# Half-panel weight waits on the tensor engine, a later slot for the m1 transpose, and a re-timed sample cache chunk schedule

A Trainium2 kernel in raw Bass, reviewed for correctness before it was run.

## The reference

~~~python
import math, functools
import jax, jax.numpy as jnp
from jax import lax
import numpy as np
D_MODEL = 1024
BATCH = 1
SEQ = 512
DEPTH = 1
DEC_BATCH = 8
DEC_SEQ = 4
PAST_LEN = 1024
PAGE_SIZE = 128
D_A = D_MODEL // 2
G_A = 4
C_G = D_A // G_A
CHUNK = 128
HEAD_DIM = 64
H_G = 8
GROUPS = ((128, 1), (512, 4), (2048, 16))
N_GROUPS = 3
N_HEADS_B = H_G * N_GROUPS
D_QKV = N_HEADS_B * HEAD_DIM
D_B_OUT = H_G * HEAD_DIM
N_KEYS = 129
SUB_BLOCK = 128
ROT_DIM = HEAD_DIM // 4
ROPE_THETA = 500000.0
D_FF = 4 * D_MODEL
D_PLE = 256
D_IN = 2 * D_A + 3 * D_QKV + 2 * D_MODEL
EPS = 1e-6
NEG = -1e30
kernel_name = "gated_gmlp_dilated_attn_decoder_step"
def _rmsnorm(x, g):
    xf = x.astype(jnp.float32)
    y = xf * lax.rsqrt(jnp.mean(xf * xf, axis=-1, keepdims=True) + EPS) * g.astype(jnp.float32)
    return y.astype(x.dtype)
def _rotary(x, pos):
    half = ROT_DIM // 2
    inv = ROPE_THETA ** (-jnp.arange(half, dtype=jnp.float32) * 2.0 / ROT_DIM)
    ang = pos.astype(jnp.float32)[:, None] * inv[None, :]
    cos = jnp.cos(ang)[:, None, :]
    sin = jnp.sin(ang)[:, None, :]
    x1 = x[..., :half].astype(jnp.float32)
    x2 = x[..., half:ROT_DIM].astype(jnp.float32)
    rot = jnp.concatenate([x1 * cos - x2 * sin, x2 * cos + x1 * sin], axis=-1).astype(x.dtype)
    return jnp.concatenate([rot, x[..., ROT_DIM:]], axis=-1)
def _chunk_mix_prompt(u, v, w_s, b_s):
    B, S, _ = u.shape
    ws = jnp.tril(w_s.astype(jnp.float32))
    vc = v.astype(jnp.float32).reshape(B, S // CHUNK, CHUNK, G_A, C_G)
    mix = jnp.einsum('gts,bcsgd->bctgd', ws, vc) + b_s.astype(jnp.float32).T[None, None, :, :, None]
    return (u.astype(jnp.float32) * mix.reshape(B, S, D_A)).astype(u.dtype)
def _chunk_mix_sample(u, v, w_s, b_s):
    B, T, _ = u.shape
    ws = jnp.tril(w_s.astype(jnp.float32))[:, :T, :T]
    vc = v.astype(jnp.float32).reshape(B, T, G_A, C_G)
    mix = jnp.einsum('gts,bsgd->btgd', ws, vc) + b_s.astype(jnp.float32)[:, :T].T[None, :, :, None]
    return (u.astype(jnp.float32) * mix.reshape(B, T, D_A)).astype(u.dtype)
def _dilated_group_prompt(q, k, v, d):
    B, S, H, Dh = q.shape
    span = SUB_BLOCK * d
    L = -(-S // span) * span
    nb = L // span
    def to_blocks(t):
        t = jnp.pad(t.astype(jnp.float32), ((0, 0), (0, L - S), (0, 0), (0, 0)))
        t = t.reshape(B, L // d, d, H, Dh).transpose(0, 2, 1, 3, 4)
        return t.reshape(B, d, nb, SUB_BLOCK, H, Dh)
    def with_prev(t):
        prev = jnp.pad(t[:, :, :-1], ((0, 0), (0, 0), (1, 0), (0, 0), (0, 0), (0, 0)))
        return jnp.concatenate([prev, t], axis=3)
    qb = to_blocks(q)
    kk = with_prev(to_blocks(k))
    vv = with_prev(to_blocks(v))
    s = jnp.einsum('brnqhd,brnkhd->brnhqk', qb, kk) / math.sqrt(Dh)
    i = jnp.arange(SUB_BLOCK)[:, None]
    j = jnp.arange(2 * SUB_BLOCK)[None, :]
    rel = SUB_BLOCK + i - j
    band = (rel >= 0) & (rel <= N_KEYS - 1)
    exists = (jnp.arange(nb)[:, None, None] > 0) | (j >= SUB_BLOCK)[None]
    mask = (band[None] & exists)[None, None, :, None]
    s = jnp.where(mask, s, NEG)
    m = jnp.max(s, axis=-1, keepdims=True)
    e = jnp.exp(s - m)
    den = jnp.sum(e, axis=-1, keepdims=True)
    o = jnp.einsum('brnhqk,brnkhd->brnhqd', e, vv) / den
    lse = (m + jnp.log(den))[..., 0]
    o = o.transpose(0, 1, 2, 4, 3, 5).reshape(B, d, L // d, H, Dh)
    o = o.transpose(0, 2, 1, 3, 4).reshape(B, L, H, Dh)[:, :S]
    lse = lse.transpose(0, 1, 2, 4, 3).reshape(B, d, L // d, H)
    lse = lse.transpose(0, 2, 1, 3).reshape(B, L, H)[:, :S]
    return o, lse
def _dilated_group_sample(q, k, v, kv_buf, d):
    T = q.shape[1]
    Wb = kv_buf.shape[2]
    kk = jnp.concatenate([kv_buf[:, 0], k.astype(kv_buf.dtype)], axis=1)
    vv = jnp.concatenate([kv_buf[:, 1], v.astype(kv_buf.dtype)], axis=1)
    idx = Wb + jnp.arange(T)[:, None] - jnp.arange(N_KEYS)[None, :] * d
    valid = idx >= 0
    idx = jnp.maximum(idx, 0)
    kg = kk[:, idx].astype(jnp.float32)
    vg = vv[:, idx].astype(jnp.float32)
    s = jnp.einsum('bthd,btjhd->bhtj', q.astype(jnp.float32), kg) / math.sqrt(q.shape[-1])
    s = jnp.where(valid[None, None], s, NEG)
    m = jnp.max(s, axis=-1, keepdims=True)
    e = jnp.exp(s - m)
    den = jnp.sum(e, axis=-1, keepdims=True)
    o = jnp.einsum('bhtj,btjhd->bhtd', e, vg) / den
    lse = (m + jnp.log(den))[..., 0]
    new_buf = jnp.stack([kk[:, -Wb:], vv[:, -Wb:]], axis=1)
    return o.transpose(0, 2, 1, 3), lse.transpose(0, 2, 1), new_buf
def _combine(outs, lses, dtype):
    w = jax.nn.softmax(jnp.stack(lses, axis=0), axis=0)[..., None]
    o = jnp.sum(w * jnp.stack(outs, axis=0), axis=0)
    return o.reshape(*o.shape[:-2], D_B_OUT).astype(dtype)
def _dilated_prompt(q, k, v):
    S = q.shape[1]
    outs, lses, states = [], [], []
    for gi, (win, dil) in enumerate(GROUPS):
        sl = slice(gi * H_G, (gi + 1) * H_G)
        o, lse = _dilated_group_prompt(q[:, :, sl], k[:, :, sl], v[:, :, sl], dil)
        outs.append(o)
        lses.append(lse)
        wb = min(win, S)
        states.append(jnp.stack([k[:, S - wb:, sl], v[:, S - wb:, sl]], axis=1))
    return _combine(outs, lses, q.dtype), states
def _dilated_sample(q, k, v, bufs):
    outs, lses, states = [], [], []
    for gi, (win, dil) in enumerate(GROUPS):
        sl = slice(gi * H_G, (gi + 1) * H_G)
        o, lse, nb = _dilated_group_sample(q[:, :, sl], k[:, :, sl], v[:, :, sl], bufs[gi], dil)
        outs.append(o)
        lses.append(lse)
        states.append(nb)
    return _combine(outs, lses, q.dtype), states
def _layer(x, pe, pos, g_mix, w_in, g_v, w_s, b_s, g_q, g_k, w_oa, w_ob, w_o,
           g_ffn, w_ff1, w_ff2, g_ple, w_ple_gate, w_ple_proj, mix_a, mix_b):
    lead = x.shape[:-1]
    h = _rmsnorm(x, g_mix)
    z = h @ w_in
    cuts = [D_A, 2 * D_A, 2 * D_A + D_QKV, 2 * D_A + 2 * D_QKV, 2 * D_A + 3 * D_QKV,
            2 * D_A + 3 * D_QKV + D_MODEL]
    u, va, q, k, v, gate_a, gate_b = jnp.split(z, cuts, axis=-1)
    u = jax.nn.gelu(u)
    va = _rmsnorm(jax.nn.gelu(va), g_v)
    a = mix_a(u, va, w_s, b_s)
    q = _rotary(_rmsnorm(q.reshape(*lead, N_HEADS_B, HEAD_DIM), g_q), pos)
    k = _rotary(_rmsnorm(k.reshape(*lead, N_HEADS_B, HEAD_DIM), g_k), pos)
    v = v.reshape(*lead, N_HEADS_B, HEAD_DIM)
    b, kv_states = mix_b(q, k, v)
    merged = jax.nn.sigmoid(gate_a) * (a @ w_oa) + jax.nn.sigmoid(gate_b) * (b @ w_ob)
    x = x + merged @ w_o
    h2 = _rmsnorm(x, g_ffn)
    x = x + jnp.square(jax.nn.relu(h2 @ w_ff1)) @ w_ff2
    gate = jax.nn.sigmoid(_rmsnorm(x, g_ple) @ w_ple_gate)
    x = x + gate * (pe @ w_ple_proj)
    return x, kv_states, va
def setup_inputs(seed: int = 0) -> dict:
    key = jax.random.key(seed)
    ks = jax.random.split(key, 32)
    f32 = jnp.float32
    def nrm(k, shape, scale=1.0):
        return jax.random.normal(k, shape, f32) * scale
    def gain(k, shape):
        return 1.0 + 0.05 * jax.random.normal(k, shape, f32)
    out = {
        "x_prompt": nrm(ks[0], (BATCH, SEQ, D_MODEL)),
        "x_sample": nrm(ks[1], (DEC_BATCH, DEC_SEQ, D_MODEL)),
        "p_prompt": nrm(ks[2], (DEPTH, BATCH, SEQ, D_PLE)),
        "p_sample": nrm(ks[3], (DEPTH, DEC_BATCH, DEC_SEQ, D_PLE)),
        "cache_kv_w128": nrm(ks[4], (DEPTH, DEC_BATCH, 2, min(GROUPS[0][0], PAST_LEN), H_G, HEAD_DIM)),
        "cache_kv_w512": nrm(ks[5], (DEPTH, DEC_BATCH, 2, min(GROUPS[1][0], PAST_LEN), H_G, HEAD_DIM)),
        "cache_kv_w2048": nrm(ks[6], (DEPTH, DEC_BATCH, 2, min(GROUPS[2][0], PAST_LEN), H_G, HEAD_DIM)),
        "g_mix": gain(ks[7], (DEPTH, D_MODEL)),
        "w_in": nrm(ks[8], (DEPTH, D_MODEL, D_IN), D_MODEL ** -0.5),
        "g_v": gain(ks[9], (DEPTH, D_A)),
        "w_s": nrm(ks[10], (DEPTH, G_A, CHUNK, CHUNK), CHUNK ** -0.5),
        "b_s": 1.0 + 0.1 * nrm(ks[11], (DEPTH, G_A, CHUNK)),
        "g_q": gain(ks[12], (DEPTH, HEAD_DIM)),
        "g_k": gain(ks[13], (DEPTH, HEAD_DIM)),
        "w_oa": nrm(ks[14], (DEPTH, D_A, D_MODEL), D_A ** -0.5),
        "w_ob": nrm(ks[15], (DEPTH, D_B_OUT, D_MODEL), D_B_OUT ** -0.5),
        "w_o": nrm(ks[16], (DEPTH, D_MODEL, D_MODEL), D_MODEL ** -0.5),
        "g_ffn": gain(ks[17], (DEPTH, D_MODEL)),
        "w_ff1": nrm(ks[18], (DEPTH, D_MODEL, D_FF), D_MODEL ** -0.5),
        "w_ff2": nrm(ks[19], (DEPTH, D_FF, D_MODEL), D_FF ** -0.5),
        "g_ple": gain(ks[20], (DEPTH, D_MODEL)),
        "w_ple_gate": nrm(ks[21], (DEPTH, D_MODEL, D_MODEL), D_MODEL ** -0.5),
        "w_ple_proj": nrm(ks[22], (DEPTH, D_PLE, D_MODEL), D_PLE ** -0.5),
    }
    return out
def reference(x_prompt, x_sample, p_prompt, p_sample, cache_kv_w128, cache_kv_w512, cache_kv_w2048,
              g_mix, w_in, g_v, w_s, b_s, g_q, g_k, w_oa, w_ob, w_o,
              g_ffn, w_ff1, w_ff2, g_ple, w_ple_gate, w_ple_proj):
    S = x_prompt.shape[1]
    T = x_sample.shape[1]
    pos_p = jnp.arange(S, dtype=jnp.int32)
    pos_s = PAST_LEN + jnp.arange(T, dtype=jnp.int32)
    xp, xs = x_prompt, x_sample
    kvp = ([], [], [])
    kvs = ([], [], [])
    cvp, cvs = [], []
    for l in range(DEPTH):
        lw = (g_mix[l], w_in[l], g_v[l], w_s[l], b_s[l], g_q[l], g_k[l], w_oa[l], w_ob[l], w_o[l],
              g_ffn[l], w_ff1[l], w_ff2[l], g_ple[l], w_ple_gate[l], w_ple_proj[l])
        xp, st_p, va_p = _layer(xp, p_prompt[l], pos_p, *lw,
                                mix_a=_chunk_mix_prompt, mix_b=_dilated_prompt)
        bufs = (cache_kv_w128[l], cache_kv_w512[l], cache_kv_w2048[l])
        xs, st_s, va_s = _layer(xs, p_sample[l], pos_s, *lw,
                                mix_a=_chunk_mix_sample,
                                mix_b=functools.partial(_dilated_sample, bufs=bufs))
        for gi in range(N_GROUPS):
            kvp[gi].append(st_p[gi])
            kvs[gi].append(st_s[gi])
        cvp.append(va_p[:, S - CHUNK:])
        cvs.append(va_s)
    kv128_prompt = jnp.stack(kvp[0], axis=0)
    kv512_prompt = jnp.stack(kvp[1], axis=0)
    kv2048_prompt = jnp.stack(kvp[2], axis=0)
    kv128_sample = jnp.stack(kvs[0], axis=0)
    kv512_sample = jnp.stack(kvs[1], axis=0)
    kv2048_sample = jnp.stack(kvs[2], axis=0)
    chunk_v_prompt = jnp.stack(cvp, axis=0)
    chunk_v_sample = jnp.stack(cvs, axis=0)
    return (xp, xs, kv128_prompt, kv512_prompt, kv2048_prompt,
            kv128_sample, kv512_sample, kv2048_sample, chunk_v_prompt, chunk_v_sample)
_drawn_inputs = setup_inputs
def setup_inputs(seed=0):
    import zlib
    import numpy as np
    out = dict(_drawn_inputs(seed))
    spreads = {}
    factors = {'g_q': 8.0, 'g_ple': 23.658}
    for name, (base, spread) in spreads.items():
        noise = np.random.default_rng([zlib.crc32(name.encode()), seed]).standard_normal(out[name].shape)
        drawn = base * np.exp(spread * noise) if base else spread * noise
        out[name] = __import__('jax').numpy.asarray(drawn.astype(out[name].dtype))
    for name, factor in factors.items():
        out[name] = (out[name] * factor).astype(out[name].dtype)
    return out
~~~

## The kernel before

This version passed the check below.

Parts that the change does not touch are left out, as marked.

~~~python
import numpy as np
import concourse.bass as bass
from concourse import mybir
from contextlib import ExitStack
F32, F32R, BF16 = mybir.dt.float32, mybir.dt.float32r, mybir.dt.bfloat16
ALU, ACT, AX = mybir.AluOpType, mybir.ActivationFunctionType, mybir.AxisListType
D, SEQ, NB, T = 1024, 512, 8, 4
NS = NB * T
NT = SEQ + NS
HALF = NT // 2
H, HD, NG = 8, 64, 3
WIN = (128, 512, 1024)
QKV = H * NG * HD
DA, DPLE, DFF = 512, 256, 4096
KD = D // 128
HP = 2 * KD + 1
EPS, SCALE = 1e-6, HD ** -0.5
GELU_A, GELU_B = 0.044715, 0.7978845608028654
PANELS = []
for _g in range(NG):
    for _kind in ("q", "k", "v"):
        PANELS += [(_kind, _g, 0), (_kind, _g, 1)]
# ... lines 23 to 26 left out
P_FF = len(PANELS)
NATURAL = ("k", "q", "v", "va")
COLS = {"oa": 512, "ob": 512, "pj": 1024}
UNITS = []
# ... lines 31 to 33 left out
U_FF = len(UNITS)
NFF = 4
FF_PANELS, FF_UNITS = 8, 16
P_PG, U_PG = P_FF + NFF * FF_PANELS, U_FF + NFF * FF_UNITS
STAGED = [k not in ("v", "ga", "gb", "pj") for (_, k, _, _, _) in UNITS]
UNIT = {}
for _u, (_p, _kind, _g, _i, _s) in enumerate(UNITS):
    UNIT[_kind, _i * (COLS.get(_kind, 256) // 128) + _s if _kind not in NATURAL else (_g, _i, _s)] = _u
SQ_KINDS = ("k", "q", "va", "u")
# ... lines 43 to 52 left out
GELU = [u for u in range(U_FF) if UNITS[u][1] in ("va", "u")]
def zc(u):
    return sum(STAGED[:u + 1]) + max(0, u + 1 - U_FF)
def panel_end(p):
    if p < P_FF:
        return max(u for u in range(U_FF) if UNITS[u][0] == p) + 1
    return U_FF + 2 * (p - P_FF + 1)
def kqn(u):
# ... lines 61 to 66 left out
SEVENS = [p for p in range(P_FF, P_PG) if seven(p)]
ALL_PANELS = range(P_PG + 4)
SPLITS, PAIRS = [], []
# ... lines 70 to 72 left out
PRODUCTS = ("p1", "p2", "p5", "p6", "p4", "p3", "p7")
READY, PANEL_START, PAIR_FREE = {}, {}, {}
# ... lines 75 to 93 left out
def raw_before(p):
    return max((x for x in range(p) if raw_set(x) == raw_set(p)), default=None)
def raw_loads(p):
    return sum(raw_set(x) == raw_set(p) for x in range(p + 1))
def bank_pair(u):
    uu = (u - U_FF) % FF_UNITS
    p = P_FF + (u - U_FF) // 2
    if u >= U_PG or p < ff_panel(0, 2):
        return u % 2
    if seven(p):
        return (2 if (p - P_FF) % 2 == 0 else 0) + u % 2
    return (uu - 8 + 2) % 4
def pair_before(u):
    return max(x for x in range(U_FF - 2, u) if (bank_pair(x) if x >= U_FF else x % 2) == bank_pair(u)) if bank_pair(u) < 2 or any(
        bank_pair(x) == bank_pair(u) for x in range(U_FF, u)) else None
def late_split(s):
    _, kind, _, _, sub = UNITS[s]
    return sub == 0 and (kind in NATURAL or kind == "oa")
def stores_heads(u):
    _, kind, g, _, sub = UNITS[u]
    return sub == 2 or (kind == "k" and not (g == 0 and sub == 0))
PIECES = [(0, 2 * c + x, b) for c in range(H // 2) for b in range(2) for x in range(2)] + [(1, h, 0) for h in range(H)] + [(2, h, 0) for h in range(H)]
PIECE_SLOT = [18 + j for j in range(16)] + [36 + j for j in range(8)] + [54 + j for j in range(8)]
S_AT = {s: j for j, s in enumerate(PIECE_SLOT)}
def paired(j):
    return j < 30
def score_bank(j):
    return j % 2 if paired(j) else 0
NEXT_IN_BANK = {j: next((x for x in range(j + 1, len(PIECES)) if score_bank(x) == score_bank(j)), None) for j in range(len(PIECES))}
MASKED_BY_ACT = [x for x in NEXT_IN_BANK.values() if x is not None]
KEYS = (32, 32, 16)
CHUNKS = []
for _g in range(NG):
    for _kind in ("keys", "values"):
        CHUNKS += [(_kind, _g, _j, 2) for _j in range(0, KEYS[_g], 2)] + [(_kind, _g, KEYS[_g], 1)]
NCH = len(CHUNKS)
RING = 5
CHUNKS_IN_SLOT = ("000000000101202202102102102102213122102102102102112111"
                  "112103121010030112010100120313200000000000")
CHUNKS_AT = {_s: int(_n) for _s, _n in enumerate(CHUNKS_IN_SLOT)}
CH_SLOT = [_s for _s in sorted(CHUNKS_AT) for _ in range(CHUNKS_AT[_s])]
assert len(CH_SLOT) == NCH, (len(CH_SLOT), NCH)
CH_AT = {}
for _n, _s in enumerate(CH_SLOT):
    CH_AT.setdefault(_s, []).append(_n)
CH_FIRST = {(k, g): [c[:2] for c in CHUNKS].index((k, g)) for k in ("keys", "values") for g in range(NG)}
CH_LAST = {(k, g): max(n for n, c in enumerate(CHUNKS) if c[:2] == (k, g)) for k in ("keys", "values") for g in range(NG)}
KEYS_END = [CH_SLOT[CH_LAST["keys", g]] for g in range(NG)]
VALUES_END = CH_SLOT[CH_LAST["values", NG - 1]]
def kind_count(n):
    return sum(1 for c in CHUNKS[:n + 1] if c[0] == CHUNKS[n][0])
SLOTS = U_FF
COPY_AT = [s for s in range(0, 96, 3) if s not in (48, 51, 54, 57)] + [97, 99, 100, 102]
V_BACK = {35: (1, 0), 39: (1, 1), 53: (2, 0), 57: (2, 1)}
X_STEPS = {7: (2,), 11: (3,), 14: (4,)}
TJOBS = {}
TINDEX = {}
def _plan_tjobs():
    n = 0
    order = []
    for s in range(SLOTS):
        if s >= 2 and UNITS[s - 2][1] in ("k", "q") and UNITS[s - 2][4] < 2:
            order.append((s, ("qk", s - 2)))
        if s - 1 in S_AT:
            order.append((s, ("pt", S_AT[s - 1])))
        if s == 53:
            order.append((s, ("ws",)))
        if s == 65:
            order += [(s, ("mixs",))] + [(s, ("mix", g)) for g in range(4)]
        if s == KEYS_END[2] + 1:
            order.append((s, ("m1",)))
        if s == KEYS_END[2] + 3:
            order.append((s, ("m2",)))
# ... lines 167 to 186 left out
SJOBS = {}
SINDEX = {}
# ... lines 189 to 208 left out
STEPS = {s: small_steps(s) for s in range(SLOTS)}
def build(nc, t):
    ctx = ExitStack()
    with ctx:
        base = (nc.sbuf_base + 31) // 32 * 32
        A_H = 0
        A_W = A_H + 2 * KD * NT * 4
        A_C = A_W + 2 * 4096 + 4 * 8192
        A_QK = A_C + 4 * NT * 4
        A_QK1 = A_QK + KD * NT * 4
        A_V = A_QK1 + KD * NT * 4
        A_O = A_V + KD * NT * 4
        OB = 4 * H * 66 * 4
        A_F = A_O + 3 * OB
        A_X = A_O + KD * NT * 4
        A_R = A_F + 4096 + 8192
        A_S = A_R + RING * 4096
        ends = [0]
        def sb(name, shape, dt, at):
            size = int(np.prod(shape[1:])) * (2 if dt == BF16 else 4)
            ends[0] = max(ends[0], at + size)
            return nc.alloc_sbuf_tensor_at(name, shape, dt, offset=base + at)
        h_hi = sb("h_hi", [128, KD, NT], F32R, A_H)
        h_lo = sb("h_lo", [128, KD, NT], F32R, A_H + KD * NT * 4)
# ... lines 233 to 239 left out
        hs = [sb(f"hs{x}", [128, 4, 2 * NS], F32R, (A_QK, A_QK1)[x] + 8 * SEQ * 4) for x in range(2)]
        x2_hi = sb("x2_hi", [128, KD, NT], F32R, A_QK)
        x2_lo = sb("x2_lo", [128, KD, NT], F32R, A_V)
        va = sb("va", [128, 4, DA], F32, A_QK1)
        uT = sb("uT", [128, 4, NT], F32, A_QK1 + 4 * DA * 4)
        mA = sb("mA", [128, KD, NT], F32, A_QK1)
        proj = sb("proj", [128, KD, NT], F32, A_QK1)
        V = [sb(f"V{g}", [128, 4, H, HD + 1], F32, A_V + 4 * NT * 4 * g) for g in range(2)]
# ... lines 248 to 267 left out
        PT = sb("PT", [128, 2, 512], F32, A_F + 8192)
# ... lines 269 to 286 left out
        A_K = at
# ... lines 288 to 290 left out
        A_T, XB = A_X + KD * NT * 4, 4 * HALF * 4
# ... lines 292 to 319 left out
        def pb(name, shape):
            return ctx.enter_context(nc.psum_tensor(name, shape, F32))
# ... lines 322 to 325 left out
        def sem(name):
            return ctx.enter_context(nc.semaphore(name))
# ... lines 328 to 347 left out
        MERGED = {UNIT["ob", m]: m for m in range(KD)}
# ... lines 349 to 415 left out
        q_rows = nc.dram_tensor("q_rows", [NG, NS, 512], F32, kind="Internal").ap()
        V_STORES = [16, 16 * 4, 16 * 4]
# ... lines 418 to 420 left out
        FIN_STORES = [0, 0, 0]
# ... lines 422 to 445 left out
        def block_of(flat, m):
            return flat.rearrange("p (k n) -> p k n", k=4)[:, :, 128 * m:128 * m + 128]
        def banks(u):
            return (gm[:, 0:2], gm[:, 2:4], psT, psSO)[bank_pair(u)]
        block = ctx.enter_context(nc.Block())
        @block.sync
        def _(sp):
            def load_panel(p):
                q = raw_before(p)
                j = (p - P_FF) // FF_PANELS if P_FF <= p < P_PG else None
                for hh in range(2):
                    if q is not None:
                        sp.wait_ge(w_lo_done, SPLITS[q] + (4 - hh if seven(q) else hh + 1))
                    if raw_set(p) == 1 and raw_loads(p) == 1:
                        sp.wait_ge(unit_ready, PANEL_START[ff_panel(0, 2)])
# ... lines 461 to 541 left out
            for m0, m1 in ((0, 4), (4, 7), (7, 8)):
                cols = slice(128 * m0, 128 * m1)
                sp.wait_ge(y_nat, m1)
                sp.dma_start(t["y_sample"][:, cols], xs[:, cols]).then_inc(y_stored, 16)
                if m1 < KD:
                    sp.wait_ge(t_out, TINDEX[("y", m1 - 1)] + 1)
                    sp.dma_start(t["y_prompt"].rearrange("(b p) d -> p b d", p=128)[:, :, cols], xn[:, :, cols]).then_inc(y_stored, 16)
            sp.wait_ge(cache_copied, 16 * (64 + 32 + 16))
# ... lines 550 to 558 left out
        def _(act):
# ... lines 560 to 564 left out
            def split_hi(pp, r, free):
                for hh in range(2):
                    act.wait_ge(w_landed[0][hh], (pp + 1) * 16)
                    if hh == 0 and free is not None:
                        act.wait_ge(unit_ready, free)
                    nc.scalar.copy(w_hi[:, r, hh * 1024:(hh + 1) * 1024], w_raw[:, hh]).then_inc(w_hi_done, 1)
            def half_hi(pp, hh):
                act.wait_ge(w_landed[0][hh], (pp + 1) * 16)
                act.wait_ge(unit_ready, panel_end(pp - 2))
                nc.scalar.copy(w_hi[:, pp % 2, hh * 1024:(hh + 1) * 1024], w_raw[:, hh]).then_inc(w_hi_done, 1)
            def pair_hi(p, hh, n):
                act.wait_ge(unit_ready, PAIR_FREE[PAIRS[p] + n - 4])
                nc.scalar.copy(w_pair(w_hi, PAIRS[p] + n).rearrange("p (k n) -> p k n", k=4), raw(p, hh)).then_inc(w_hi_done, 1)
            def raw_hi(p, hh):
                act.wait_ge(w_landed[raw_set(p)][hh], raw_loads(p) * 16)
                pair_hi(p, hh, 0 if seven(p) else hh)
            def one_hi(p):
                n = SEVENS.index(p)
                act.wait_ge(w_landed[raw_set(p)][0], raw_loads(p) * 16)
                if n >= 2:
                    act.wait_ge(unit_ready, READY[SEVENS[n - 2], "p1"])
                nc.scalar.copy(w_one_hi[:, n % 2].rearrange("p (k n) -> p k n", k=4), raw(p, 0)[:, :, 0:128]).then_inc(w_hi_done, 1)
            def sums_hi(p, hh, n):
                act.wait_ge(w_summed, 4 * SEVENS.index(p) + 4)
# ... lines 589 to 600 left out
            def squares_hi(p, m):
                j, uu = divmod(2 * (p - P_FF) + m, FF_UNITS)
                act.wait_ge(z_used, j * FF_UNITS + zc(U_FF) + uu)
                nc.scalar.copy(x2_hi[:, uu], z[:, m]).then_inc(hid_hi, 1)
            def stage_slot(u):
                n = zc(u)
# ... lines 607 to 611 left out
                return (n - 1) % 2
            def square_heads(u, rows, at, src, heads, r):
                n = kqn(u)
                if n >= 4:
# ... lines 616 to 717 left out
            def gained_hi(n, m, zu):
                act.wait_ge(z_used, zu)
                if n == 1 and m == 0:
                    act.wait_ge(w_lo_done, SPLITS[ff_panel(NFF - 1, 5)] + 2)
                nc.scalar.activation(h_hi[:, m], xT[:, m], ACT.Copy, scale=gcol[:, n + 1, m:m + 1]).then_inc(h_hi_done, 1)
            def take_transposes(job):
# ... lines 724 to 764 left out
                elif kind == "sb":
                    v = src[:, 0:4 * NS].rearrange("p (c n) -> p c n", c=4)
                    nc.scalar.copy(x2_hi[:, 4:8, SEQ:NT], v).then_inc(ab_hi, 1)
                    nc.scalar.copy(sq[:, 0, 0:4 * NS], src[:, 0:4 * NS]).then_inc(t_out, 1)
                elif kind == "mix":
# ... lines 770 to 798 left out
            def take_output(j):
                g, hd, pair = PIECES[j]
                O = (O_blk, O1, O2)[g]
# ... lines 802 to 805 left out
                W = HD + 1
# ... lines 807 to 846 left out
            for s in range(SLOTS):
# ... lines 848 to 882 left out
                for job in SJOBS.get(s, []):
                    j = job[1]
                    g_, hd, pair = PIECES[j]
                    O = (O_blk, O1, O2)[g_]
# ... lines 887 to 924 left out
                if s == 65:
                    act.wait_ge(s_ready, SINDEX[("piece", 31)] + 1)
                    for g_ in range(4):
                        act.wait_ge(mix_done, g_ + 2)
                        nc.scalar.copy(x2_hi[:, g_], uT[:, g_]).then_inc(ab_hi, 1)
            def take_y(m):
                n = TINDEX[("y", m)]
# ... lines 932 to 939 left out
            def hidden_unit(j, uu):
# ... lines 941 to 943 left out
                r = (zc(U_FF) - 1 + uu) % 2
                nc.scalar.activation(z[:, r].rearrange("p (n c) -> p n c", n=2), banks(u)[:, :, 0:HALF], ACT.Relu).then_inc(unit_out, 1)
                act.wait_ge(unit_out, u + 1)
                nc.scalar.activation(x2_hi[:, uu], z[:, r], ACT.Square).then_inc(hid_hi, 1)
                if uu == 0:
                    act.wait_ge(n_sum, 2)
# ... lines 950 to 1020 left out
                        for half in range(2):
                            act.wait_ge(half_z, half + 1)
                            cols = slice(half * HALF, (half + 1) * HALF)
                            nc.scalar.activation(z[:, r, cols], z[:, r, cols], ACT.Tanh, scale=0.5).then_inc(gate_tanh, 1)
                    else:
                        act.wait_ge(unit_out, u + 1)
                        nc.scalar.activation(z[:, r], z[:, r], ACT.Tanh, scale=0.5).then_inc(gate_tanh, 1)
                    if m >= 1:
                        take_y(m - 1)
            take_y(KD - 1)
        @block.tensor
        def _(pe):
            def small_step(s, n):
                kind, what = STEPS[s][n]
                if kind == "transposes":
                    transposes(what)
                elif kind == "scores":
                    scores(what)
                else:
                    values(what)
            def between(u, g, groups):
                if u == 0 and g in X_STEPS:
                    for a in X_STEPS[g]:
                        x_transposes(a)
                if u == U_FF and g == 1:
                    norm_spread(0)
                if u == U_PG and g == 4:
                    norm_sum(1)
                if u == U_PG + 1 and g == 2:
                    norm_spread(1)
                if 0 < u < SLOTS and u != UNIT["wo", 0]:
                    n_steps = len(STEPS[u - 1])
                    for n in range(n_steps):
                        if max(1, (n + 1) * groups // (n_steps + 1)) == g + 1:
                            small_step(u - 1, n)
            def natural_unit(u):
                p, kind, g, i, sub = UNITS[u]
                r, n = p % 2, 256
                if u >= 3:
                    pe.wait_ge(unit_out, u - 2)
                for x in range(2 if sub < 2 else 1):
                    if u < 2:
                        pe.wait_ge(h_lo_done, 4 * u + 2 * x + 2)
                    for k in range(KD):
                        if sub < 2:
                            tile = slice(128 * (2 * sub + x), 128 * (2 * sub + x) + 128)
                            lh, ll = h_hi[:, k, tile], h_lo[:, k, tile]
                            out = gm[:, u % 3, n * x:n * x + n]
                        wh, wl = w_hi[:, r, k * n:k * n + n], w_lo[:, r, k * n:k * n + n]
                        if sub < 2:
                            nc.tensor.matmul(out, lh, wh, start=k == 0, stop=False)
                            nc.tensor.matmul(out, ll, wh, start=False, stop=False)
                            last = nc.tensor.matmul(out, lh, wl, start=False, stop=k == KD - 1)
                        else:
                            if u == 2:
                                pe.wait_ge(h_lo_done, KD + 1)
                            both, out = hs[k // 4][:, k % 4], gm[0:2 * NS, u % 3, 0:n]
                            nc.tensor.matmul(out, both, wh, start=k == 0, stop=False)
                            last = nc.tensor.matmul(out, both, wl, start=False, stop=k == KD - 1)
                        if x * KD + k < (2 if sub < 2 else 1) * KD - 1:
                            between(u, x * KD + k, (2 if sub < 2 else 1) * KD)
                last.then_inc(unit_ready, 1)
                return last
            def block_unit(r, n, c0, nk, pair, rh, rl, k0=0, wait_k=None, u=0):
                for k in range(nk):
                    if wait_k is not None:
                        pe.wait_ge(*wait_k(k))
                    wh = w_hi[:, r, k * n + c0:k * n + c0 + 128]
                    wl = w_lo[:, r, k * n + c0:k * n + c0 + 128]
                    for w, x, first, end in ((wh, rh, k == 0, False), (wh, rl, False, False), (wl, rh, False, k == nk - 1)):
                        for half in range(2):
                            last = nc.tensor.matmul(pair[:, half, 0:HALF], w, x[:, k0 + k, half * HALF:(half + 1) * HALF],
                                                    start=first, stop=end)
                    if k < nk - 1:
                        between(u, k, nk)
                last.then_inc(unit_ready, 1)
                return last
            def unit_by_halves(r, pair):
                for half in range(2):
                    for k in range(KD):
                        wh, wl = [x[:, r, k * 256 + 128:k * 256 + 256] for x in (w_hi, w_lo)]
                        for w, x, first, end in ((wh, h_hi, k == 0, False), (wh, h_lo, False, False), (wl, h_hi, False, k == KD - 1)):
                            last = nc.tensor.matmul(pair[:, half, 0:HALF], w, x[:, k, half * HALF:(half + 1) * HALF], start=first, stop=end)
                    last.then_inc(half_ready, 1)
            def unit(u):
                p, kind, g, i, sub = UNITS[u]
                if sub == 0:
                    pe.wait_ge(w_hi_done, 2 * (p + 1))
                    pe.wait_ge(w_lo_done, 2 * (p + 1))
                if kind in NATURAL:
                    last = natural_unit(u)
                else:
                    b2 = gm[:, 2 * (u % 2):2 * (u % 2) + 2]
                    pe.wait_ge(unit_out, u if UNITS[u - 1][1] in NATURAL and (u - 1) % 3 // 2 == u % 2 else u - 1)
                    n = COLS.get(kind, 256)
                    r = p % 2
                    if kind in ("u", "ga", "gb"):
                        last = block_unit(r, n, 128 * sub, KD, b2, h_hi, h_lo, u=u)
                    elif kind in ("oa", "ob"):
                        k0 = 0 if kind == "oa" else 4
                        wk = (lambda k: (ab_lo, k + 1)) if u == UNIT["oa", 0] else None
                        if wk is None:
                            pe.wait_ge(ab_lo, 4 if kind == "oa" else 9)
                        last = block_unit(r, n, 128 * sub, 4, b2, x2_hi, x2_lo, k0, wk, u)
                    elif kind == "wo":
                        wk = (lambda k: (h_lo_done, KD + 1 + k + 1)) if (i, sub) == (0, 0) else None
                        last = block_unit(r, n, 128 * sub, KD, b2, h_hi, h_lo, 0, wk, u)
                    elif kind == "pj":
                        pe.wait_ge(h_lo_done, HP + 3)
                        last = block_unit(r, n, 128 * sub, 2, b2, pT_hi, pT_lo)
            def t_bank(job):
                n = TINDEX[job]
                if n >= 2:
                    pe.wait_ge(t_out, n - 1)
                return psT[:, n % 2]
            def x_transposes(a):
                pe.wait_ge(x_scaled, a + 1)
                if a == 3:
                    pe.wait_ge(h_lo_done, 2)
                if a == 4:
                    pe.wait_ge(h_lo_done, 4)
                    for k in range(KD):
# ... lines 1143 to 1150 left out
            def transposes(job):
# ... lines 1152 to 1187 left out
                elif kind == "ws":
                    pe.wait_ge(ws_done, 1)
                    for g in range(4):
                        last = tr(out[:, 128 * g:128 * g + 128], ws_tril[:, g], ident[:])
                elif kind == "m1":
                    pe.wait_ge(smp_masked, NG)
                    last = tr(out[0:H, 0:128], sm[:, 0], ident[:])
# ... lines 1195 to 1222 left out
            def scores(job):
# ... lines 1224 to 1236 left out
                else:
                    blocks = []
                    for x in range(2):
                        for y in range(2):
                            b = 2 * pair + x
                            if b - 1 + y >= 0:
                                blocks.append((256 * x + 128 * y, slice(128 * b, 128 * b + 128), slice(128 * (b - 1 + y), 128 * (b + y))))
                for at, qs, ks in blocks:
                    for jj in both:
                        hd = PIECES[jj][1]
# ... lines 1247 to 1251 left out
            def values(j):
# ... lines 1253 to 1260 left out
                W = HD + 1
# ... lines 1262 to 1304 left out
            for s in range(SLOTS):
                if s == UNIT["wo", 0]:
                    for n in range(len(STEPS[s - 1])):
                        small_step(s - 1, n)
                unit(s)
                if s == UNIT["pj", 3]:
                    norm_sum(0)
            def weights_in(p):
                pe.wait_ge(w_hi_done, SPLITS[p] + 2)
                pe.wait_ge(w_lo_done, SPLITS[p] + 2)
                return PAIRS[p] // 2 % 2
            def pair_free(u):
# ... lines 1317 to 1324 left out
            def seven_products(p):
                n, u, s = SEVENS.index(p), U_FF + 2 * (p - P_FF), PAIRS[p]
                (A, C), (Dd, B) = (banks(u)[:, 0], banks(u)[:, 1]), (banks(u + 1)[:, 0], banks(u + 1)[:, 1])
                one = [x[:, n % 2].rearrange("p (k n) -> p k n", k=4) for x in (w_one_hi, w_one_lo)]
                bd, yu, wv = [[[block_of(w_pair(x, s + y), m) for x in (w_hi, w_lo)] for m in range(2)] for y in range(3)]
                first, second = slice(0, HALF), slice(HALF, NT)
                x11, x21, x22 = [[x[:, k:k + 4, cols] for x in (h_hi, h_lo)] for k, cols in ((0, first), (4, first), (4, second))]
                t1, t2, t3, t4 = [[xc_hi[x], xc_lo[x]] for x in range(4)]
                pe.wait_ge(w_lo_done, SPLITS[p] + 1)
                pair_free(u + 1)
                product(p, "p1", B, one, x11, True)
                pe.wait_ge(w_lo_done, SPLITS[p] + 2)
                pair_free(u)
                product(p, "p2", A, bd[0], x21, True)
                pe.wait_ge(w_lo_done, SPLITS[p] + 3)
                if n == 0:
                    pe.wait_ge(xc_lo_done, 4)
                product(p, "p5", C, yu[1], t1, True)
                pe.wait_ge(w_lo_done, SPLITS[p] + 4)
                pe.wait_ge(part_out, 4 * n + 1)
                product(p, "p6", B, wv[0], t2, False)
# ... lines 1346 to 1350 left out
            def early_and_late(p, early):
                j, u = (p - P_FF) // FF_PANELS, U_FF + 2 * (p - P_FF)
                r = PAIRS[p] // 2 % 2
                for k0, k1 in ((0, early), (early, KD)):
                    for sub in range(2):
                        if k0 == 0:
                            pair_free(u + sub)
                        for k in range(k0, k1):
                            if sub == 0:
                                if k % 4 == 0:
                                    pe.wait_ge(w_lo_done, SPLITS[p] + k // 4 + 1)
                                pe.wait_ge(hid_lo, j * KD + (k + 1))
                            wh, wl = [x[:, r, k * 256 + 128 * sub:k * 256 + 128 * sub + 128] for x in (w_hi, w_lo)]
                            for w, x, first, end in ((wh, x2_hi, k == 0, False), (wh, x2_lo, False, False), (wl, x2_hi, False, k == KD - 1)):
                                for half in range(2):
                                    last = nc.tensor.matmul(banks(u + sub)[:, half, 0:HALF], w, x[:, k, half * HALF:(half + 1) * HALF],
                                                            start=first, stop=end, skip_group_check=True)
                        if k1 == KD:
                            last.then_inc(unit_ready, 1)
            def hidden_panel(p):
                if seven(p):
                    seven_products(p)
                    return
                j, q = divmod(p - P_FF, FF_PANELS)
                if q == 4:
                    early_and_late(p, 6)
                    return
                r = weights_in(p)
                for sub in range(2):
                    uu = 2 * q + sub
                    u = U_FF + j * FF_UNITS + uu
                    pair_free(u)
                    if q < 4:
                        wk = (lambda k: (h_lo_done, HP + 3 + k + 1)) if uu == 0 else None
                        block_unit(r, 256, 128 * sub, KD, banks(u), h_hi, h_lo, 0, wk, u)
                    else:
                        block_unit(r, 256, 128 * sub, KD, banks(u), x2_hi, x2_lo)
            for p in range(P_FF, P_PG):
                hidden_panel(p)
            for i in range(4):
                r = weights_in(P_PG + i)
                for sub in range(2):
                    u = U_PG + 2 * i + sub
                    m = 2 * i + sub
                    pair_free(u)
                    wk = (lambda k: (h_lo_done, HP + 3 + KD + k + 1)) if m == 0 else None
                    if m == KD - 1:
                        unit_by_halves(r, banks(u))
                    else:
                        block_unit(r, 256, 128 * sub, KD, banks(u), h_hi, h_lo, 0, wk, u)
                    if m >= 1:
                        y_transposes(m - 1)
            y_transposes(KD - 1)
        @block.vector
        def _(dve):
            steps = [0]
            vec = nc.vector
            def link(ins):
                steps[0] += 1
                ins.then_inc(dve_step, 1)
                dve.wait_ge(dve_step, steps[0])
            def split_lo(pp, r):
                for hh in range(2):
                    dve.wait_ge(w_hi_done, pp * 2 + (hh + 1))
                    cols = slice(hh * 1024, hh * 1024 + 1024)
                    vec.tensor_tensor(w_lo[:, r, cols], w_raw[:, hh], w_hi[:, r, cols].bitcast(F32),
                                      ALU.subtract).then_inc(w_lo_done, 1)
            def half_lo(pp, hh):
                cols = slice(hh * 1024, hh * 1024 + 1024)
                dve.wait_ge(w_hi_done, pp * 2 + (hh + 1))
                vec.tensor_tensor(w_lo[:, pp % 2, cols], w_raw[:, hh], w_hi[:, pp % 2, cols].bitcast(F32),
                                  ALU.subtract).then_inc(w_lo_done, 1)
            def pair_lo(p, hh, n):
                x = PAIRS[p] + n
                dve.wait_ge(w_hi_done, SPLITS[p] + ((2, 3, 4)[n] if seven(p) else n + 1))
                vec.tensor_tensor(w_pair(w_lo, x).rearrange("p (k n) -> p k n", k=4), raw(p, hh),
                                  w_pair(w_hi, x).rearrange("p (k n) -> p k n", k=4).bitcast(F32), ALU.subtract).then_inc(w_lo_done, 1)
            def one_lo(p):
                n = SEVENS.index(p)
                dve.wait_ge(w_hi_done, SPLITS[p] + 1)
                vec.tensor_tensor(w_one_lo[:, n % 2].rearrange("p (k n) -> p k n", k=4), raw(p, 0)[:, :, 0:128],
                                  w_one_hi[:, n % 2].rearrange("p (k n) -> p k n", k=4).bitcast(F32), ALU.subtract).then_inc(w_lo_done, 1)
            def add_blocks(p, n):
                top, low = [[raw(p, hh)[:, :, 128 * m:128 * m + 128] for m in range(2)] for hh in range(2)]
                out, other = ((low[1], top[1]), (top[1], top[0]), (top[0], low[1]), (low[0], top[0]))[n]
                if n == 0:
                    dve.wait_ge(w_lo_done, SPLITS[p] + 2)
                else:
                    dve.wait_ge(w_summed, 4 * SEVENS.index(p) + n)
                vec.tensor_tensor(out, out, other, ALU.add).then_inc(w_summed, 1)
            def add_parts(p, m):
# ... lines 1442 to 1448 left out
                else:
                    dve.wait_ge(z_used, j * FF_UNITS + zc(U_FF) - 1)
                vec.tensor_tensor(z[:, m].rearrange("p (n c) -> p n c", n=2), banks(u)[:, :, 0:HALF],
                                  sq[:, m].rearrange("p (n c) -> p n c", n=2), ALU.add).then_inc(unit_out, 1)
            def square_parts(p, m):
                dve.wait_ge(unit_out, U_FF + 2 * (p - P_FF) + m + 1)
                vec.scalar_tensor_tensor(out=z[:, m], in0=z[:, m], scalar=0.0, in1=z[:, m], op0=(ALU.max, ALU.min)[m],
                                         op1=ALU.mult).then_inc(z_used, 1)
            def squares_lo(p, m):
                j, uu = divmod(2 * (p - P_FF) + m, FF_UNITS)
                dve.wait_ge(z_used, j * FF_UNITS + (zc(U_FF) + uu))
                dve.wait_ge(hid_hi, j * KD + (uu + 1))
                vec.tensor_tensor(x2_lo[:, uu], z[:, m], x2_hi[:, uu].bitcast(F32), ALU.subtract).then_inc(hid_lo, 1)
            def combine(n):
                first, second = slice(0, HALF), slice(HALF, NT)
# ... lines 1464 to 1486 left out
            def rotate_heads(u):
# ... lines 1488 to 1494 left out
                if n >= 3:
# ... lines 1496 to 1498 left out
                    if fin_count(n - 3):
                        dve.wait_ge(fin_stored[n % 3], fin_count(n - 3))
                f, at = heads_of(u), heads_rows(u)
                gain = (gq_b if qk == "q" else gk_b)[0:rows]
                vec.tensor_tensor(f.rearrange("p (h d) -> p h d", d=HD), z[0:rows, r, 0:256 * nt].rearrange("p (h d) -> p h d", d=HD),
# ... lines 1504 to 1506 left out
                t0 = 2 * sub if sub < 2 else 4
                cos = bc(cs[at, t0:t0 + nt, 0], 2, 4)
                sn = bc(cs[at, t0:t0 + nt, 1], 2, 4)
                a = rot[at, 0:4 * nt].rearrange("p (t h) d -> p t h d", t=nt)
                b = rot2[at, 0:4 * nt].rearrange("p (t h) d -> p t h d", t=nt)
                vec.tensor_tensor(a, fv[:, :, :, 0:16], cos, ALU.mult)
                halves = "p t h (x d) -> p t h x d"
# ... lines 1514 to 1557 left out
            def take_scores(job):
# ... lines 1559 to 1561 left out
                O = (O_blk, O1, O2)[g]
# ... lines 1563 to 1567 left out
                else:
                    m, sv = O[:, 2 * pair:2 * pair + 2, hd, 65], s_bank(j).rearrange("p (a n) -> p a n", a=2)
                vec.tensor_reduce(m, sv, AX.X, ALU.max, negate=True).then_inc(max_ready, 1)
            def heads(ap):
                return ap.rearrange("p x (h d) -> p x h d", d=HD)
# ... lines 1573 to 1647 left out
            def low_gates():
                wait_values(dve, 2)
                for gg in range(4):
                    dve.wait_ge(ab_hi, gg + 1)
                    dve.wait_ge(mix_done, gg + 2)
                    vec.tensor_tensor(x2_lo[:, gg], uT[:, gg], x2_hi[:, gg].bitcast(F32), ALU.subtract).then_inc(ab_lo, 1)
            def scale_tile(a):
                rows = 128 if a < 4 else NS
# ... lines 1656 to 1681 left out
            for s in range(SLOTS):
# ... lines 1683 to 1725 left out
                if s == 72:
                    dve.wait_ge(al_exp, 1)
                    dve.wait_ge(o_moved, 256)
                    W = HD + 1
# ... lines 1730 to 1747 left out
                if s == KEYS_END[2] + 2:
                    dve.wait_ge(t_out, TINDEX[("m1",)] + 1)
                    link(vec.tensor_reduce(mm[:].rearrange("p (b t) -> p b t", t=T), mt.rearrange("p (b c t) -> p b t c", b=NB, c=4),
                                           AX.X, ALU.max))
# ... lines 1752 to 1767 left out
                if s == VALUES_END + 3:
                    dve.wait_ge(t_out, TINDEX[("sb",)] + 1)
                    vec.tensor_tensor(x2_lo[:, 4:8, SEQ:NT], sq[:, 0, 0:4 * NS].rearrange("p (c n) -> p c n", c=4),
                                      x2_hi[:, 4:8, SEQ:NT].bitcast(F32), ALU.subtract).then_inc(ab_lo, 1)
                if kind in NATURAL and sub == 2:
                    join_samples(s)
# ... lines 1774 to 1837 left out
            def hidden_unit(j, uu):
                dve.wait_ge(z_used, j * FF_UNITS + (zc(U_FF) + uu))
                dve.wait_ge(hid_hi, j * KD + (uu + 1))
                vec.tensor_tensor(x2_lo[:, uu], sqf[:, uu % 2], x2_hi[:, uu].bitcast(F32), ALU.subtract).then_inc(hid_lo, 1)
            def hidden_panel(p):
                j, q = divmod(p - P_FF, FF_PANELS)
# ... lines 1844 to 1921 left out
            def finish_half(half):
# ... lines 1923 to 1925 left out
                dve.wait_ge(half_ready, half + 1)
                vec.tensor_tensor(z[:, r, cols], banks(u)[:, half, 0:HALF], rb[:, cols], ALU.mult).then_inc(half_z, 1)
                dve.wait_ge(gate_tanh, KD + half)
                link(vec.scalar_tensor_tensor(out=z[:, r, cols], in0=z[:, r, cols], scalar=1.0, in1=proj[:, m, cols], op0=ALU.add,
# ... lines 1930 to 1947 left out
        def _(pool):
# ... lines 1949 to 2001 left out
            for s in range(SLOTS):
# ... lines 2003 to 2009 left out
                if kind in ("k", "q"):
# ... lines 2011 to 2017 left out
                    link(gp.tensor_scalar(v, v, EPS, None, ALU.add))
                    gp.tensor_tensor(v, v, mhalf[at, 0:4 * nt], ALU.pow).then_inc(rstd_ready, 1)
                for n in range(RING, NCH):
                    if s == CH_SLOT[n - RING] + 1 and CHUNKS[n][1] == 2:
# ... lines 2022 to 2101 left out
_OUTS = [("y_prompt", (1, SEQ, D)), ("y_sample", (NB, T, D))] + \
# ... lines 2103 to 2105 left out
def kernel(**inputs):
# ... lines 2107 to 2110 left out
    for name, value in list(inputs.items()) + list(constants().items()):
        a = np.ascontiguousarray(value)
        arrays[f"in_{name}"] = a
        ap[name] = nc.dram_tensor(f"in_{name}", a.shape, mybir.dt.from_np(a.dtype), kind="ExternalInput").ap()
    for name, shape in _OUTS:
        ap[name] = nc.dram_tensor(f"out_{name}", shape, F32, kind="ExternalOutput").ap()
# ... lines 2117 to 2141 left out
~~~

## The change

The change lets the tensor engine start a weight panel as soon as the first half of its hi/lo split is ready. The per-panel wait in `unit` becomes `panel_split`, which is called inside the contraction loops and waits for each 1024-column half when the loop reaches it. The `m1` transpose moves to the last gap of its unit, so that the PE waits less on the masked sample scores. Two sample cache chunks around slots 57 to 59 are rebalanced to even out the load per slot.

~~~diff
--- before.py
+++ after.py
@@ -128,9 +128,9 @@
         CHUNKS += [(_kind, _g, _j, 2) for _j in range(0, KEYS[_g], 2)] + [(_kind, _g, KEYS[_g], 1)]
 NCH = len(CHUNKS)
 RING = 5
 CHUNKS_IN_SLOT = ("000000000101202202102102102102213122102102102102112111"
-                  "112103121010030112010100120313200000000000")
+                  "112022121010030112010100120313200000000000")
 CHUNKS_AT = {_s: int(_n) for _s, _n in enumerate(CHUNKS_IN_SLOT)}
 CH_SLOT = [_s for _s in sorted(CHUNKS_AT) for _ in range(CHUNKS_AT[_s])]
 assert len(CH_SLOT) == NCH, (len(CH_SLOT), NCH)
 CH_AT = {}
@@ -1050,10 +1050,15 @@
                     norm_spread(1)
                 if 0 < u < SLOTS and u != UNIT["wo", 0]:
                     n_steps = len(STEPS[u - 1])
                     for n in range(n_steps):
-                        if max(1, (n + 1) * groups // (n_steps + 1)) == g + 1:
+                        at = groups - 1 if STEPS[u - 1][n] == ("transposes", ("m1",)) else max(1, (n + 1) * groups // (n_steps + 1))
+                        if at == g + 1:
                             small_step(u - 1, n)
+            def panel_split(p, n, k):
+                if k * n % 1024 == 0:
+                    pe.wait_ge(w_hi_done, 2 * p + k * n // 1024 + 1)
+                    pe.wait_ge(w_lo_done, 2 * p + k * n // 1024 + 1)
             def natural_unit(u):
                 p, kind, g, i, sub = UNITS[u]
                 r, n = p % 2, 256
                 if u >= 3:
@@ -1061,8 +1066,10 @@
                 for x in range(2 if sub < 2 else 1):
                     if u < 2:
                         pe.wait_ge(h_lo_done, 4 * u + 2 * x + 2)
                     for k in range(KD):
+                        if sub == 0 and x == 0:
+                            panel_split(p, n, k)
                         if sub < 2:
                             tile = slice(128 * (2 * sub + x), 128 * (2 * sub + x) + 128)
                             lh, ll = h_hi[:, k, tile], h_lo[:, k, tile]
                             out = gm[:, u % 3, n * x:n * x + n]
@@ -1082,8 +1089,10 @@
                 last.then_inc(unit_ready, 1)
                 return last
             def block_unit(r, n, c0, nk, pair, rh, rl, k0=0, wait_k=None, u=0):
                 for k in range(nk):
+                    if u < U_FF and UNITS[u][4] == 0:
+                        panel_split(UNITS[u][0], n, k)
                     if wait_k is not None:
                         pe.wait_ge(*wait_k(k))
                     wh = w_hi[:, r, k * n + c0:k * n + c0 + 128]
                     wl = w_lo[:, r, k * n + c0:k * n + c0 + 128]
@@ -1103,11 +1112,8 @@
                             last = nc.tensor.matmul(pair[:, half, 0:HALF], w, x[:, k, half * HALF:(half + 1) * HALF], start=first, stop=end)
                     last.then_inc(half_ready, 1)
             def unit(u):
                 p, kind, g, i, sub = UNITS[u]
-                if sub == 0:
-                    pe.wait_ge(w_hi_done, 2 * (p + 1))
-                    pe.wait_ge(w_lo_done, 2 * (p + 1))
                 if kind in NATURAL:
                     last = natural_unit(u)
                 else:
                     b2 = gm[:, 2 * (u % 2):2 * (u % 2) + 2]
@@ -1383,9 +1389,9 @@
                     if q < 4:
                         wk = (lambda k: (h_lo_done, HP + 3 + k + 1)) if uu == 0 else None
                         block_unit(r, 256, 128 * sub, KD, banks(u), h_hi, h_lo, 0, wk, u)
                     else:
-                        block_unit(r, 256, 128 * sub, KD, banks(u), x2_hi, x2_lo)
+                        block_unit(r, 256, 128 * sub, KD, banks(u), x2_hi, x2_lo, u=u)
             for p in range(P_FF, P_PG):
                 hidden_panel(p)
             for i in range(4):
                 r = weights_in(P_PG + i)
~~~

## The check

The check is the build for the chip, then a run in the instruction-level simulator with its race detector on. The run must end, and the outputs must be finite and agree with the reference within bounds. The ways it can end:

A. it passes
B. a data race: two accesses to the same memory (SBUF, PSUM or DRAM) that nothing orders, a PSUM bank conflict among them
C. a semaphore race: a wait that different increments can meet, or an increment or clear that is not ordered with a wait and can change what the wait sees
D. deadlock or hang: instructions wait on each other for ever, whether the build finds the cycle, the simulator stops, or the run times out
E. NaN or inf turns up in an output or on the way
F. wrong values: finite, but they differ from the reference by more than the check allows
G. a read of memory that was never written or still holds another tile's data, or an access out of bounds
H. the build refuses the kernel: no space, an operand or instruction that the hardware rules do not allow, or a check of the builder such as low-precision accumulation
I. the chip stops the program with an error

## The review, before the run

**Chunk schedule.** The digits for slots 57–59 go from 1,0,3 to 0,2,2, so the total stays 86 = NCH and the assert holds.
- Only chunk 56 (57→58) and chunk 57 (59→58) move. Both belong to the group 1 values, chunks 51–67.
- `KEYS_END` for groups 1 and 2 stays 52 and 79, and `VALUES_END` stays 84, so the m1 and m2 slots do not move.
- Chunk order is unchanged, and ring reuse is derived from `CH_SLOT[n - RING]`. Chunk 57 needs chunk 52's slot, which is freed at slot 54. Safe.

**m1 placement.** The new `at = groups - 1` matches `g = groups - 2`, which is the last `between` call in both unit kinds, so the step is still issued exactly once. It stays in unit 81, and no new PE wait falls between the old and new points that could depend on m1's consumers. A later transpose in the same step list would be reordered. The visible piece, mix and m2 jobs are not in slot 80, though part of the plan is not shown.

**Half-panel arithmetic.** The splits write columns `hh*1024:(hh+1)*1024` and increment `w_hi_done` and `w_lo_done` once per half, in order.
- With n=256 the waits fall at k=0 and k=4, with n=512 at k=0 and k=2, and with n=1024 at k=0 and k=1. The targets are 2p+1 and 2p+2, which is correct.
- In `natural_unit` the waits sit in sub 0, x 0, and that loop covers all eight k before x 1 or a later sub runs. Safe.
- Raw buffer reloads wait on `w_lo_done`, and slot reuse waits on `unit_ready`. Neither relied on the removed PE wait.
- PE waits only move later, so no new cycle is visible.

**Who passes `u` to `block_unit`.** The new guard is `if u < U_FF and UNITS[u][4] == 0: panel_split(UNITS[u][0], n, k)`, and the parameter defaults to `u=0`.
- The u, ga, gb, oa, ob and wo calls pass `u`. The hidden x2 call is changed to pass `u=u`, and `weights_in` or `early_and_late` guards those panels.
- The pj call is still `block_unit(r, n, 128 * sub, 2, b2, pT_hi, pT_lo)`. All eight pj units therefore run with u=0, whose sub is 0, and call `panel_split(0, 1024, k)`. This waits for counts 1 and 2, which were met at panel 0.
- The old `pe.wait_ge(w_lo_done, 2 * (p + 1))` for the pj panel is gone, and nothing replaces it.

**What is left to order pj.** The remaining waits are `unit_out >= u - 1` and `h_lo_done >= HP + 3`.
- The pj panel reuses the hi/lo buffers of the panel two before it, so its split can begin only once that panel is consumed. If pj directly follows the four wo panels, that is during the last wo panel.
- For pj 0, `unit_out` reaches back to the staging of the wo unit before last. ACT performs that staging. It may cover the `w_hi` copies by ACT program order.
- It does not cover DVE's `w_lo` subtraction in the same slot. Of DVE's progress, that staging depends only on an older `z_used`.
- `h_lo_done` at HP+3 is DVE's pT split. It covers `w_lo` only if the hidden DVE loop places the last pT split after the pj panel split.
- Otherwise the PE read of `w_lo[:, r]`, as `wl`, is unordered with the DVE write. The engines run independent streams, so likely timing does not count as order.

In simulated time the split probably finishes during the last wo units. The values would then be right, and the fault would appear as a race report instead of wrong output.

**Least trust:** the pj call with its default `u`.

Chances: A 0.25, B 0.62, C 0.02, D 0.04, E 0.01, F 0.04, G 0.01, H 0.01, I 0.00.

Forecast: B

## The result

The version failed with a data race.

~~~text
RaceCondition: Single-core race (core 0)
READ(w_lo_53) without proper synchronization with prior op WRITE(w_lo_53) which is DVE instruction #626, but this READ is only synchronized with DVE instructions through #625.
Prior Instruction I-13437 : DVE TensorTensor wait:S[w_hi_done]>=77 out=[dt.float32r@w_lo_53_set:[[4096, 128], [1, 1024]]] in=[dt.float32@w_raw_51_set:[[2048, 128], [1, 1024]], dt.float32@w_hi_52_set:[[4096, 128], [1, 1024]]] op=AluOpType.subtract  update:S[w_lo_done]++1
Current Instruction I-8242 :  PE Matmult out=[dt.float32@gm_set:[[2048, 128], [1, 272]]] in=[dt.float32r@pT_hi_96_set:[[1088, 128], [1, 272]], dt.float32r@w_lo_53_set:[[4096, 128], [1, 128]]] start_tensor_calc=False stop_tensor_calc=False tile_size=(128, 128) tile_position=(0, 0) 
~~~

## The repair

A later version passed the same check. Against the failing version:

~~~diff
--- before.py
+++ after.py
@@ -1082,22 +1082,22 @@
                             if u == 2:
                                 pe.wait_ge(h_lo_done, KD + 1)
                             both, out = hs[k // 4][:, k % 4], gm[0:2 * NS, u % 3, 0:n]
                             nc.tensor.matmul(out, both, wh, start=k == 0, stop=False)
                             last = nc.tensor.matmul(out, both, wl, start=False, stop=k == KD - 1)
                         if x * KD + k < (2 if sub < 2 else 1) * KD - 1:
                             between(u, x * KD + k, (2 if sub < 2 else 1) * KD)
                 last.then_inc(unit_ready, 1)
                 return last
-            def block_unit(r, n, c0, nk, pair, rh, rl, k0=0, wait_k=None, u=0):
+            def block_unit(r, n, c0, nk, pair, rh, rl, k0=0, wait_k=None, u=0, split=None):
                 for k in range(nk):
-                    if u < U_FF and UNITS[u][4] == 0:
-                        panel_split(UNITS[u][0], n, k)
+                    if split is not None:
+                        panel_split(split, n, k)
                     if wait_k is not None:
                         pe.wait_ge(*wait_k(k))
                     wh = w_hi[:, r, k * n + c0:k * n + c0 + 128]
                     wl = w_lo[:, r, k * n + c0:k * n + c0 + 128]
                     for w, x, first, end in ((wh, rh, k == 0, False), (wh, rl, False, False), (wl, rh, False, k == nk - 1)):
                         for half in range(2):
                             last = nc.tensor.matmul(pair[:, half, 0:HALF], w, x[:, k0 + k, half * HALF:(half + 1) * HALF],
                                                     start=first, stop=end)
                     if k < nk - 1:
@@ -1114,32 +1114,33 @@
             def unit(u):
                 p, kind, g, i, sub = UNITS[u]
                 if kind in NATURAL:
                     last = natural_unit(u)
                 else:
                     b2 = gm[:, 2 * (u % 2):2 * (u % 2) + 2]
                     pe.wait_ge(unit_out, u if UNITS[u - 1][1] in NATURAL and (u - 1) % 3 // 2 == u % 2 else u - 1)
                     n = COLS.get(kind, 256)
                     r = p % 2
+                    split = p if sub == 0 else None
                     if kind in ("u", "ga", "gb"):
-                        last = block_unit(r, n, 128 * sub, KD, b2, h_hi, h_lo, u=u)
+                        last = block_unit(r, n, 128 * sub, KD, b2, h_hi, h_lo, u=u, split=split)
                     elif kind in ("oa", "ob"):
                         k0 = 0 if kind == "oa" else 4
                         wk = (lambda k: (ab_lo, k + 1)) if u == UNIT["oa", 0] else None
                         if wk is None:
                             pe.wait_ge(ab_lo, 4 if kind == "oa" else 9)
-                        last = block_unit(r, n, 128 * sub, 4, b2, x2_hi, x2_lo, k0, wk, u)
+                        last = block_unit(r, n, 128 * sub, 4, b2, x2_hi, x2_lo, k0, wk, u, split)
                     elif kind == "wo":
                         wk = (lambda k: (h_lo_done, KD + 1 + k + 1)) if (i, sub) == (0, 0) else None
-                        last = block_unit(r, n, 128 * sub, KD, b2, h_hi, h_lo, 0, wk, u)
+                        last = block_unit(r, n, 128 * sub, KD, b2, h_hi, h_lo, 0, wk, u, split)
                     elif kind == "pj":
                         pe.wait_ge(h_lo_done, HP + 3)
-                        last = block_unit(r, n, 128 * sub, 2, b2, pT_hi, pT_lo)
+                        last = block_unit(r, n, 128 * sub, 2, b2, pT_hi, pT_lo, split=split)
             def t_bank(job):
                 n = TINDEX[job]
                 if n >= 2:
                     pe.wait_ge(t_out, n - 1)
                 return psT[:, n % 2]
             def x_transposes(a):
                 pe.wait_ge(x_scaled, a + 1)
                 if a == 3:
                     pe.wait_ge(h_lo_done, 2)
@@ -1384,19 +1385,19 @@
                 r = weights_in(p)
                 for sub in range(2):
                     uu = 2 * q + sub
                     u = U_FF + j * FF_UNITS + uu
                     pair_free(u)
                     if q < 4:
                         wk = (lambda k: (h_lo_done, HP + 3 + k + 1)) if uu == 0 else None
                         block_unit(r, 256, 128 * sub, KD, banks(u), h_hi, h_lo, 0, wk, u)
                     else:
-                        block_unit(r, 256, 128 * sub, KD, banks(u), x2_hi, x2_lo, u=u)
+                        block_unit(r, 256, 128 * sub, KD, banks(u), x2_hi, x2_lo)
             for p in range(P_FF, P_PG):
                 hidden_panel(p)
             for i in range(4):
                 r = weights_in(P_PG + i)
                 for sub in range(2):
                     u = U_PG + 2 * i + sub
                     m = 2 * i + sub
                     pair_free(u)
                     wk = (lambda k: (h_lo_done, HP + 3 + KD + k + 1)) if m == 0 else None
~~~

## Which parts matter

Each of these was run through the same check:

- only the part of the repair at lines 1091 to 1094 (from `def block_unit(r, n, c0, nk, pair, rh, rl, k0=0, wait_k=None, u=0):`) of the failing version: failed with a data race, as before
- only the part of the repair at lines 1393 to 1393 (from `block_unit(r, 256, 128 * sub, KD, banks(u), x2_hi, x2_lo, u=u)`) of the failing version: failed with a data race, as before
- the repair without its part at lines 1130 to 1136 (from `last = block_unit(r, n, 128 * sub, 4, b2, x2_hi, x2_lo, k0, wk, u)`) of the failing version: failed with a data race, as before
- the repair without its part at lines 1393 to 1393 (from `block_unit(r, 256, 128 * sub, KD, banks(u), x2_hi, x2_lo, u=u)`) of the failing version: passed the check

## Why

**The fault.** The change deletes the per-panel wait from `unit`:

`pe.wait_ge(w_hi_done, 2 * (p + 1))`
`pe.wait_ge(w_lo_done, 2 * (p + 1))`

Its replacement inside `block_unit` chooses the panel from the argument `u`:

`if u < U_FF and UNITS[u][4] == 0:`
`panel_split(UNITS[u][0], n, k)`

The projection call passes no `u`: `last = block_unit(r, n, 128 * sub, 2, b2, pT_hi, pT_lo)`. The default `u=0` names the first unit, which is sub 0 of panel 0. With n = 1024 the helper waits for `w_hi_done` and `w_lo_done` to reach 1 at k = 0 and 2 at k = 1. Both counts were met when panel 0 was used, so the waits order nothing for the projection panel.

**The message.** The matmul reads `pT_hi`, which among the printed calls only the pj call does. It uses `w_lo` as stationary operand with start and stop both false. In the product list that is `(wl, rh, False, k == nk - 1)` at k = 0, so columns 0 to 1023 of the panel.

The write waits for `w_hi_done` >= 77. In `split_lo` and `half_lo` alike the target is `pp * 2 + (hh + 1)`, so 77 gives panel 38, half 0. This is the half that the matmul reads. The PE's waits up to this read, `unit_out` and `h_lo_done` at `HP + 3` among them, covered DVE only through #625, and the write is #626.

Before the change, the wait for `w_lo_done` >= 78 covered both halves of panel 38.

**The repair.** `block_unit` gets a separate argument `split`, and `unit` sets `split = p if sub == 0 else None`. The pj call passes it. The PE then waits for 77 at k = 0 and 78 at k = 1 in sub 0, and later subs follow in PE order. The increment sits on the DVE subtraction itself, `.then_inc(w_lo_done, 1)`, so the wait orders the read after that write. This is a cure, not a silenced check.

**What the runs of parts show.**
- The `block_unit` edit alone still races. No caller passes `split` there, so no block unit issued from `unit` waits for its panel.
- The repair without lines 1130 to 1136 still races. That part covers the oa/ob, wo and pj calls together, so the run does not isolate pj. The `pT_hi` operand in the first message does.
- Line 1393 has nothing to do with the fault. That edit alone still races, and the repair passes without it. For that call `u >= U_FF`, so the guard was off.

The chunk digits and the `m1` placement stay in the passing version, so they are not the cause.

**A smaller form, not run.** Adding only `u=u` to the pj call would restore the right panel number. It would also make `between` look at `STEPS[u - 1]` for pj units. The separate `split` argument avoids that.

**Not settled.** The evidence does not say which DVE instruction #625 is or which semaphore carried the order that far. The tool names one pair, so it has no report on the second half of `w_lo`. It does not show whether the values would have been wrong.

## On a chip

It could do harm on a chip. The engines run their own instruction streams, ordered only by semaphores, and the Trainium skill's "Trainium Architecture — The Big Picture" calls unsynchronised access to the same memory a real hazard. If DVE were late, the PE would multiply with earlier contents of `w_lo`; whether the timing would allow that is not shown.

## The review in hindsight

The forecast of B was right and so was the place. The deciding step was to list every caller of `block_unit` and ask which ones pass `u`. That found "All eight pj units therefore run with u=0, whose sub is 0, and call `panel_split(0, 1024, k)`", with waits for counts 1 and 2 that were already met.

The review then asked whether another wait covered the panel by accident. It treated the two weight buffers separately: `w_hi` perhaps covered by ACT program order, `w_lo` not. The message names `w_lo`. The review left open how far `h_lo_done` reaches on DVE. The tool settles that the PE's waits reached #625, one instruction short.

Its remark that the values would then be right has no run behind it. No other flaw bears on the result.

## What to carry to other kernels

When a wait moves from a common caller into a helper, list every call of the helper and check that each one passes the argument that selects the wait. A default that names a valid index, such as unit 0, can turn the wait into one that is already met, so that nothing hangs and the order is lost. Put numbers into the semaphore target for each caller, and follow the hi and lo buffers separately, since different engines write them.
